# A change to a kernel

A Trainium2 kernel in Tile. Each change is traced through the code before it is run; then its result is given, and at the end why.

## The inputs

From the reference program:

~~~python
D_MODEL = 1024
BATCH = 1
SEQ = 1024
DEPTH = 1
D_PLE = 256
D_FF = 2816
NH_M = 4
DV_M = D_MODEL // 8
DK_M = DV_M // 2
CHUNK_M = 64
CONV_W = 4
NH_F = 8
DH_F = D_MODEL // 16
Q_BLOCK = 128
D_MIX = NH_M * DV_M + NH_F * DH_F
IN_SIZES = (2 * NH_M * DK_M, NH_M * DV_M, NH_M * DV_M, 2 * NH_M,
            NH_F * DH_F, NH_F * DH_F, NH_F * DH_F, NH_F)
N_IN = sum(IN_SIZES)
EPS = 1e-6
MLSTM_F_BIAS = 3.0
FOX_F_BIAS = 2.0
kernel_name = "hymba_mlstm_fox_macaron"
_drawn_inputs = setup_inputs
def setup_inputs(seed: int = 0) -> dict:
    key = jax.random.key(seed)
    ks = jax.random.split(key, 24)
    f32 = jnp.float32
    def nrm(k, shape, fan_in):
        return jax.random.normal(k, shape, f32) * fan_in ** -0.5
    def gain(k, n):
        return 1.0 + 0.02 * jax.random.normal(k, (DEPTH, n), f32)
    b_gates = jnp.concatenate(
        [0.1 * jax.random.normal(ks[9], (DEPTH, NH_M), f32),
         MLSTM_F_BIAS + 0.1 * jax.random.normal(ks[10], (DEPTH, NH_M), f32)], axis=-1)
    return {
        "x": jax.random.normal(ks[0], (BATCH, SEQ, D_MODEL), f32),
        "p": jax.random.normal(ks[1], (DEPTH, BATCH, SEQ, D_PLE), f32),
        "ffn1_norm": gain(ks[2], D_MODEL),
        "ffn1_w_gate": nrm(ks[3], (DEPTH, D_MODEL, D_FF), D_MODEL),
        "ffn1_w_up": nrm(ks[4], (DEPTH, D_MODEL, D_FF), D_MODEL),
        "ffn1_w_down": nrm(ks[5], (DEPTH, D_FF, D_MODEL), D_FF),
        "mix_norm": gain(ks[6], D_MODEL),
        "w_in": nrm(ks[7], (DEPTH, D_MODEL, N_IN), D_MODEL),
        "conv_qk": nrm(ks[8], (DEPTH, CONV_W, 2 * NH_M * DK_M), CONV_W),
        "b_mlstm_gates": b_gates,
        "b_fox_f": FOX_F_BIAS + 0.1 * jax.random.normal(ks[11], (DEPTH, NH_F), f32),
        "mlstm_out_norm": gain(ks[12], NH_M * DV_M),
        "fox_out_norm": gain(ks[13], NH_F * DH_F),
        "w_out": nrm(ks[14], (DEPTH, D_MIX, D_MODEL), D_MIX),
        "ffn2_norm": gain(ks[15], D_MODEL),
        "ffn2_w_gate": nrm(ks[16], (DEPTH, D_MODEL, D_FF), D_MODEL),
        "ffn2_w_up": nrm(ks[17], (DEPTH, D_MODEL, D_FF), D_MODEL),
        "ffn2_w_down": nrm(ks[18], (DEPTH, D_FF, D_MODEL), D_FF),
        "ple_gate_norm": gain(ks[19], D_MODEL),
        "w_ple_gate": nrm(ks[20], (DEPTH, D_MODEL, D_MODEL), D_MODEL),
        "w_ple_proj": nrm(ks[21], (DEPTH, D_PLE, D_MODEL), D_PLE),
        "ple_proj_norm": gain(ks[22], D_MODEL),
        "final_norm": 1.0 + 0.02 * jax.random.normal(ks[23], (D_MODEL,), f32),
    }
def setup_inputs(seed=0):
    import zlib
    import numpy as np
    out = dict(_drawn_inputs(seed))
    spreads = {}
    factors = {'ffn1_norm': 5.541,
     'mix_norm': 2.888,
     'mlstm_out_norm': 58.832,
     'fox_out_norm': 35.842,
     'ffn2_norm': 8.0,
     'ple_gate_norm': 64.0,
     'ple_proj_norm': 60.92,
     'final_norm': 8.47}
    for name, (base, spread) in spreads.items():
        noise = np.random.default_rng([zlib.crc32(name.encode()), seed]).standard_normal(out[name].shape)
        drawn = base * np.exp(spread * noise) if base else spread * noise
        out[name] = __import__('jax').numpy.asarray(drawn.astype(out[name].dtype))
    for name, factor in factors.items():
        out[name] = (out[name] * factor).astype(out[name].dtype)
    return out
~~~

## The kernel

This version passes the check below. Parts that the changes do not touch are left out, as marked.

~~~python
import itertools
from contextlib import ExitStack
import concourse.bass as bass
import concourse.tile as tile
from concourse import mybir
from concourse._compat import with_exitstack
from concourse.masks import make_identity
F32 = mybir.dt.float32
F32R = mybir.dt.float32r
AF = mybir.ActivationFunctionType
ALU = mybir.AluOpType
AX = mybir.AxisListType
PSUM = bass.MemoryType.PSUM
P = 128
S = 1024
# ... lines 16 to 23 left out
class Net:
    def __init__(self, ctx, tc):
# ... lines 26 to 31 left out
        self.rp = pool("rp", bufs=4)
        self.wp = pool("wp", bufs=4)
        self.xp = pool("xp", bufs=4)
# ... lines 35 to 42 left out
        self.tD = self.dp.tile([P, 3, 4, 512], F32, tag="tD", name="tD")
# ... lines 44 to 49 left out
        r = self.rp.tile([P, KT, P], F32, tag="raw", name="raw")
# ... lines 51 to 53 left out
        r = self.rp.tile([P, D], F32, tag="raw", name="raw")
        self.nc.sync.dma_start(out=r, in_=w[r0:r0 + P, :])
        return r
    def split(self, raw, pool=None, tag="w", aside=False, bufs=None):
        pool = pool or self.wp
        shape = list(raw.shape)
        hi, lo = (pool.tile(shape, F32R, tag=tag + n, name=tag + n, **({"bufs": bufs} if bufs else {})) for n in ("hi", "lo"))
        self.split_from(hi, lo, raw, aside)
        return hi, lo
    def split2(self, raw, aside=False):
        return [self.split(raw[:, 4 * j:4 * j + 4, :], aside=aside) for j in range(2)]
    def row_bcast(self, row, name):
        t = self.rp.tile([P, row.shape[-1]], F32, tag="raw", name=name)
        self.nc.sync.dma_start(out=t, in_=row.partition_broadcast(P))
        return t
    def acc(self, name="acc"):
        return self.ps.tile([P, 512], F32, tag="acc", name=name, bufs=1)
# ... lines 71 to 80 left out
    def split_from(self, hi, lo, src, aside=False):
        self.nc.scalar.copy(out=hi, in_=src)
# ... lines 83 to 95 left out
        return tuple(self.xp.tile([P, 4, 512], F32R, tag=t, name=t) for t in ("xhi", "xlo"))
    def new_xt(self):
        return [[self.xunit() for _ in range(2)] for _ in range(2)]
    def normer(self, src, gain, dst):
        nc = self.nc
        queue = []
        def rows(i):
            xn = self.rp.tile([P, D], F32, tag="raw", name="xn")
            self.norm_rows(src(i), gain, xn)
            queue.append((i, xn))
        def transposes():
            i, xn = queue.pop(0)
            for b, (hi, lo) in enumerate(dst(i)):
                pt = self.tr()
                for j in range(4):
                    k = 4 * b + j
                    nc.tensor.transpose(pt[:, j, :], xn[:, k * P:(k + 1) * P], self.ident)
                self.split_from(hi, lo, pt)
        def step(i):
            rows(i)
            if i:
                transposes()
        step.rows, step.next = rows, transposes
        return step
    def into(self, xt):
        def dst(i):
            c = (i % 4) * P
            return [[t[:, :, c:c + P] for t in u] for u in xt[i // 4]]
        return dst
    def turned(self, B, rows):
        if "ps" in B:
            pt = B["ps"].tile([P, 512], F32, tag="pp", name="pt", bufs=5).rearrange("p (a b) -> p a b", a=4)
        else:
            pt = self.tr()
        for j in range(4):
            self.nc.tensor.transpose(pt[:, j, :], rows[:, j * P:(j + 1) * P], self.ident)
        return pt
    def wino_normer(self, src, gain, B, rows, bufs):
        nc = self.nc
        queue, kept = [], []
        def step(i):
            if i < bufs[1]:
                xn = rows.tile([P, D], F32, tag="xk", name="xn", bufs=bufs[1])
                kept.append(xn)
            else:
                xn = rows.tile([P, D], F32, tag="xn", name="xn", bufs=bufs[0])
            self.norm_rows(src(i), gain[0], xn)
            o = None
            if i >= 4 and i - 4 < bufs[1]:
                o = kept.pop(0)
            elif i >= 4:
                o = self.rp.tile([P, D], F32, tag="raw", name="xo")
                nc.sync.dma_start(out=o, in_=self.xnD[:, i - 4, :])
            queue.append((i, xn, o))
            if i:
                finish()
        def finish():
            i, xn, o = queue.pop(0)
            c = (i % 4) * P
            put = lambda name, src: self.split_from(B[name][0][:, :, c:c + P], B[name][1][:, :, c:c + P], src)
            quad = lambda t, b: t[:, b * 512:b * 512 + 512].rearrange("p (a c) -> p a c", a=4)
            pa = self.turned(B, xn[:, 0:512])
            pb = self.turned(B, xn[:, 512:1024])
            a, b = quad(xn, 0), quad(xn, 1)
            if i < 4:
# ... lines 161 to 167 stand in the diff
            oa, ob = quad(o, 0), quad(o, 1)
            sub = lambda d, x, y, e=nc.vector: e.tensor_tensor(out=d, in0=x, in1=y, op=ALU.subtract)
            sub(a, pa, oa)
            put("B22", pb)
            sub(b, pb, a)
            put("T1", a)
# ... lines 174 to 180 stand in the diff
        hi, lo = B[name]
        for k in range(4):
            self.nc.scalar.copy(out=hi[:, k, :], in_=lo[:, k, :].bitcast(F32))
# ... lines 184 to 190 stand in the diff
            def blk(t, k):
                if t not in st:
                    st[t] = self.raw_cols(w, (m + (t == "b")) * P)
                return st[t][:, 4 * k:4 * k + 4, :]
            def comb(name, x, y, op):
                st[name] = pools["tmp"].tile([P, 4, P], F32, tag="S", name=name, bufs=3)
                nc.vector.tensor_tensor(out=st[name], in0=x(), in1=y(), op=op)
                return st[name]
            a0 = "a0" if m == 0 else "a"
            A11, A12, A21, A22 = (lambda: blk("a", 0)), (lambda: blk("a", 1)), (lambda: blk("b", 0)), (lambda: blk("b", 1))
            S1 = lambda: comb("S1", A21, A22, ALU.add)
            S3 = lambda: comb("S3", A11, A21, ALU.subtract)
            def S2():
                return st["S2"] if "S2" in st else comb("S2", lambda: st["S1"], A11, ALU.subtract)
            def S4():
                S2()
                return comb("S4", A12, lambda: st["S2"], ALU.subtract)
            t2k = lambda name, tag, bufs=2: pools["tmp"].tile([P, 512], F32, tag=tag, name=name, bufs=bufs)
            add = lambda d, x, y: nc.vector.tensor_tensor(out=d, in0=x, in1=y, op=ALU.add)
            def slot(r, c):
                if which == 1:
                    return t2k("t", "u" if c else "t")
                if c not in s:
                    s[c] = pools["tmp"].tile([P, 2, 512], F32, tag="s", name="s")
                s[r, c] = s[c][:, r, :]
                return s[r, c]
            def out(r, c, x, y, t):
                if y is not None:
                    add(t, x, y)
                    x = t
                if which == 0:
                    nc.scalar.activation(out=t, in_=x, func=AF.Silu)
                    return
                nc.vector.tensor_tensor(out=t, in0=x, in1=s[r, c], op=ALU.mult)
                st["H", r, c] = t
                hidden(r, c)
            def hidden(r, c):
                def put(j, x):
                    nc.sync.dma_start(out=self.hidD[:, ORDER.index(j), m // 2, :], in_=x)
                def sub(d, x, y):
                    nc.vector.tensor_tensor(out=d, in0=x, in1=y, op=ALU.subtract)
                t = st["H", r, c]
                if (r, c) == (1, 0):
                    put(2, t)
                    x = pools["x"].tile([P, 512], F32, tag="x", name="x")
                    sub(x, t, st["H", 0, 0])
                    put(3, x)
                    return
                if r == c:
                    put(1 + 3 * r, t)
                if ("H", 0, 1) in st and ("H", 1, 1) in st:
                    x = pools["x"].tile([P, 512], F32, tag="x", name="x")
                    h0, h1, h2 = st["H", 0, 0], st["H", 0, 1], st["H", 1, 1]
                    sub(x, h0, h1)
                    put(7, x)
                    add(h1, h1, h2)
                    put(5, h1)
                    sub(h0, h1, h0)
                    put(6, h0)
            def block01():
                if "C" in st and "U2" in st:
                    out(0, 1, st["C"], st["U2"], st["U2"])
            def after(n, acc):
                if n == 1:
                    st["u"] = t2k("p1", "p1", 1)
                    nc.scalar.copy(out=st["u"], in_=acc)
                elif n == 2:
                    out(0, 0, acc, st["u"], slot(0, 0))
                elif n == 5:
                    st["t5"] = slot(1, 1)
                    nc.scalar.copy(out=st["t5"], in_=acc)
                elif n == 3:
                    st["C"] = acc
                    block01()
                elif n == 6:
                    st["U2"] = slot(0, 1)
                    nc.scalar.copy(out=st["U2"], in_=acc)
                    block01()
                elif n == 7:
                    out(1, 1, acc, st["t5"], st["t5"])
                else:
                    out(1, 0, acc, None, slot(1, 0))
            def op(n, left, right):
                def prep():
                    if right in ("T2", "T3", "T4"):
                        st[n] = self.split(left(), pools["x"], "v", bufs=2)
                    else:
                        st[n] = self.split(left())
                def run():
                    bank = {6: 1, 7: 1, 4: 1, 3: 5}.get(n, n)
                    if bank == n:
                        st["acc", n] = pools["ps"].tile([P, 512], F32, tag="pp", name="pp", bufs=5)
                    acc = st["acc", bank]
                    (ah, al), (bh, bl) = st[n], B[right]
                    for k in range(4):
# ... lines 286 to 291 stand in the diff
            s = {}
            both = pair(m, 0, s), pair(m, 1, s)
            if m == 0:
                ops += [x[n] for n in (1, 2, 5, 3, 6, 7, 4) for x in both]
            else:
                ops += [x[n] for x in both for n in (1, 5, 6, 2, 7, 3, 4)]
        early, ahead = 4, 2
        done = ran = 0
        def prep(n):
            nonlocal done
            while done < min(n, len(ops)):
                ops[done][0]()
                done += 1
        def products(hi=len(ops)):
            nonlocal ran
            while ran < hi:
                if ran >= early:
                    prep(ran + 1 + ahead)
# ... lines 310 to 316 stand in the diff
        W = {}
        def weights(name, tiles):
            c, n = int(name[0]) - 1, int(name[1]) - 1
            W[name] = [tiles[q // 4][:, q % 4, :] for q in range(NQ)]
            for b, t in enumerate(tiles):
                q, e = 4 * b, min(4 * b + 4, NQ)
                nc.sync.dma_start(out=t[:, :e - q, :], in_=wv[c][:, q:e, n * 512:n * 512 + 512])
                yield
        xs = [t.bitcast(F32) for _ in range(3) for t in self.xunit()]
        run_all(weights("11", xs[:3]))
        sh, sl = self.xunit()
        units = [(j, q) for j in ORDER + (8,) for q in range(NQ)]
        raws, ops, p, T4 = {}, {}, {}, {}
        def quarter(c, dt=F32R):
            return p["dn"].tile([P, 4, 512], dt, tag=f"w{c}", name="w", bufs=3 + c)
        def fetch(j, q):
            e = min(q + 2, NQ)
            if j in (4, 8):
                t = p["dn"].tile([P, 2, 256], F32, tag="ar", name="ar", bufs=2)
                nc.sync.dma_start(out=t[:, :e - q, :], in_=self.hidD[:, 6, q:e, (j == 8) * 256:(j == 8) * 256 + 256])
                raws[j, q], raws[j, q + 1] = t[:, :e - q, :], None
            else:
                t = self.rp.tile([P, 2, 512], F32, tag="raw", name="ar")
                nc.sync.dma_start(out=t[:, :e - q, :], in_=self.hidD[:, ORDER.index(j), q:e, :])
                for x in range(q, e):
                    raws[j, x] = t[:, x - q, :]
        def prep(n):
            j, q = units[n]
            for u in units[n:n + 3]:
                if u not in raws:
                    fetch(*u)
            raw = raws.pop((j, q))
            w = lambda name: W[name][q]
            sub = lambda d, x, y: nc.vector.tensor_tensor(out=w(d), in0=w(x), in1=w(y), op=ALU.subtract)
            if j in (4, 8):
                if raw is not None:
                    e = raw.shape[1]
                    p["a"] = [p["dn"].tile([P, 2, 256], F32R, tag=t, name=t, bufs=2) for t in ("ah", "al")]
                    self.split_from(*(t[:, :e, :] for t in p["a"]), raw)
                if j == 4:
                    if q % 4 == 0:
                        p["t4"] = [quarter(c) for c in (0, 1)]
                    T4[q] = [t[:, q % 4, :] for t in p["t4"]]
                    self.split_from(T4[q][0], T4[q][1], W["22"][q])
                ops[n] = [t[:, q % 2, :] for t in p["a"]], T4[q]
                return
            if j == 5:
                sub("11", "12", "11")
            elif j == 6:
                sub("11", "22", "11")
            a = self.split(raw.rearrange("p (a c) -> p a c", a=4))
            a = [t.rearrange("p a c -> p (a c)") for t in a]
            b = sh[:, n % 4, :], sl[:, n % 4, :]
            self.split_from(b[0], b[1], w({1: "11", 2: "21", 5: "11", 3: "22", 6: "11", 7: "12"}[j]))
            if j == 3:
                sub("12", "22", "12")
            elif j == 6:
                sub("22", "21", "11")
            ops[n] = a, b
        yield
        done = 2
        for n in range(done):
            prep(n)
        yield
        with tc.tile_pool(reuse_waits="tile", name="dn", bufs=1, side="right") as dn, \
# ... lines 382 to 390 left out
            def evict(j, i):
                a = acc[i]
                if j == 1:
                    nc.scalar.copy(out=u[i], in_=a)
                    return lambda: upd(i, 0, u[i])
                elif j in (2, 3):
                    upd(i, j == 3, a)
                elif j == 5:
                    upd(4 + i, 1, a)
                    upd(i, 1, a)
                elif j == 6:
                    nc.vector.tensor_tensor(out=u[i], in0=a, in1=u[i], op=ALU.add)
                    return lambda: upd(i, 1, u[i])
                elif j == 7:
# ... lines 405 to 408 left out
            for n, (j, q) in enumerate(units):
                while done < min(n + 3, len(units)):
                    prep(done)
# ... lines 412 to 414 left out
                (ah, al), (bh, bl) = ops.pop(n)
                tiles = {4: (0, 1), 8: (2, 3)}.get(j, range(4))
                rest = []
                for x, i in enumerate(tiles):
# ... lines 419 to 422 left out
                    if q == NQ - 1:
                        rest.append(evict(j, i))
# ... lines 425 to 429 left out
    def ffn(self, h, gain, w_gate, w_up, w_down, norms, hook, bufs, rest, early=False, release=None, home=None):
        back = home or (lambda i: self.hD[:, i, :])
        B = {n: self.xunit() for n in ("B11", "B21", "B22", "T1")}
        pools = {}
        prepare, products = self.swiglu(B, w_gate, w_up, pools)
        with ExitStack() as ctx:
# ... lines 436 to 439 left out
            with ExitStack() as rows:
                h[NT - 2:] = self.residual(rows)
                g = []
                load_gain = lambda: g.append(self.row_bcast(gain, "gain"))
                step = self.wino_normer(lambda i: h[i], g, B, pool("nr", rows, bufs=1, side="right"), bufs)
                if early:
                    working()
                norms(step, prepare, products, pools, load_gain)
                if not early:
                    working()
                    products(2)
                step.last()
                products(4)
                prepare(8)
                if home is None:
                    for i in (NT - 2, NT - 1):
                        self.nc.sync.dma_start(out=back(i), in_=h[i])
            if release:
                release()
            pools["x"] = xb = pool("xb", bufs=1, side="right")
            for n in ("T2", "T3", "T4"):
                B[n] = tuple(xb.tile([P, 4, 512], F32R, tag=n + t, name=n + t) for t in ("hi", "lo"))
                self.nc.sync.dma_start(out=B[n][1].bitcast(F32), in_=self.tD[:, int(n[1]) - 2, :, :])
            for n, name in enumerate(("T2", "T3", "T4")):
                products(6 + n)
                self.wino_rest(B, name)
            down = self.down(h, w_down, hook)
            products(products.total - 6)
            next(down)
            products(products.total - 2)
            next(down)
            products()
        h[NT - 2:] = self.residual(rest)
        for i in (NT - 2, NT - 1):
            self.nc.sync.dma_start(out=h[i], in_=back(i))
        run_all(down)
    def ple_rows(self, p, w_proj, ps):
        nc = self.nc
        with self.tc.tile_pool(reuse_waits="tile", name="pe", bufs=1, side="right") as pe:
            def rows(i):
                pt = self.tr()
                for k in range(2):
                    nc.tensor.transpose(pt[:, k, :], pr[i][:, k * P:(k + 1) * P], self.ident)
                ph, pl = (pe.tile([P, 2, P], F32R, tag=n, name=n, bufs=2) for n in ("ph", "pl"))
                self.split_from(ph, pl, pt[:, 0:2])
                return ph, pl
            pv = p.rearrange("(i p) d -> p i d", p=P)
            pr, raw = {}, []
            def load_p(lo, hi):
                t = self.rp.tile([P, hi - lo, DPLE], F32, tag="raw", name="pr")
                nc.sync.dma_start(out=t, in_=pv[:, lo:hi, :])
                for i in range(lo, hi):
                    pr[i] = t[:, i - lo, :]
            load_p(0, 1)
            raw.append(self.raw_rows(w_proj, 0))
            yield
            raw.append(self.raw_rows(w_proj, P))
            nxt = rows(0)
            w = [self.split(raw[0], pe, "wp0")]
            yield
            load_p(1, 4)
            w.append(self.split(raw[1], pe, "wp1"))
            yield
            load_p(4, 8)
            yield
            for i in range(NT):
                ph, pl = nxt
                if i + 1 < NT:
                    nxt = rows(i + 1)
                o = self.rp.tile([P, D], F32, tag="raw", name="pp")
                for nh in range(2):
                    cs = slice(nh * 512, nh * 512 + 512)
# ... lines 512 to 518 stand in the diff
def weave(main, fill, frac):
    a = b = 0.0
    live = True
    for cost in main:
        if cost is None:
            b += next(fill, 0.0) or 0.0
            continue
        a += cost
        while live and b < frac * a:
            cost = next(fill, -1)
            if cost is None:
                break
            live = cost != -1
            b += cost
    for cost in fill:
        assert cost is not None
def proj_stream(N, w, xt, jobs, bank=None, begun=None, aside=False):
    def get(j):
        c = jobs[j][0]
        return N.split2(N.raw_cols(w, c) if isinstance(c, int) else c(), aside)
    nxt = begun or get(0)
    for j, (_, sink, ready) in enumerate(jobs):
        cur = nxt
        while ready is not None and not ready():
            yield None
        if begun and j == 0:
            sink(0, None)
            if len(jobs) > 1:
                nxt = get(1)
        for half in range(1 if begun and j == 0 else 0, 2):
            acc = bank() if bank else N.acc("pj")
            for k in range(KT):
                (hi, lo), (xh, xl), j4 = cur[k // 4], xt[half][k // 4], k % 4
                N.mm3(acc, hi[:, j4, :], lo[:, j4, :], xh[:, j4, :], xl[:, j4, :], k == 0, k == KT - 1)
                yield 0.65
            if half == 0 and j + 1 < len(jobs):
                nxt = get(j + 1)
            sink(half, acc)
def run_all(gen):
    for _ in gen:
        pass
C_MQK, C_MV, C_MO, C_MIF, C_FQ, C_FK, C_FV, C_FF = 0, 512, 1024, 1536, 1544, 2056, 2568, 3080
NCH = 8
BIG = -(2.0 ** 100)
class Mix:
    def __init__(self, N, a):
        self.N, self.tc, self.nc = N, N.tc, N.nc
        self.a = a
        self.w = a["w_in"][0]
    def consts(self, pool):
        nc, N = self.nc, self.N
        self.ident_r = pool.tile([P, P], F32R, tag="ident_r", name="ident_r")
        nc.vector.tensor_copy(out=self.ident_r, in_=N.ident)
        m = N.rp.tile([P, P], F32, tag="raw", name="mask")
        nc.vector.memset(m, 0.0)
        nc.gpsimd.affine_select(out=m, in_=m, pattern=[[-1, P]], compare_op=ALU.is_ge, fill=BIG, base=0,
                                channel_multiplier=1)
        self.mask_r = pool.tile([P, P], F32R, tag="mask_r", name="mask_r")
        nc.vector.tensor_copy(out=self.mask_r, in_=m)
        rows = N.rp.tile([24, P], F32, tag="raw", name="prow")
        nc.sync.dma_start(out=rows[0:16, :], in_=self.a["conv_qk"][0].rearrange("j (c p) -> (j c) p", p=P))
        nc.sync.dma_start(out=rows[16:20, :], in_=self.a["mlstm_out_norm"][0].rearrange("(c p) -> c p", p=P))
        nc.sync.dma_start(out=rows[20:24, :], in_=self.a["fox_out_norm"][0].rearrange("(c p) -> c p", p=P))
# ... lines 582 to 585 left out
    def begin(self, xt):
# ... lines 587 to 589 left out
        for j, w in enumerate(self.begun):
# ... lines 591 to 595 left out
            o = N.rp.tile([P, 512], F32, tag="raw", name="begun")
            nc.scalar.copy(out=o, in_=acc)
# ... lines 598 to 600 left out
        raw = N.rp.tile([P, KT, P], F32, tag="raw", name="raw_g")
# ... lines 602 to 607 left out
    def gates(self, xt, keep, gp, bank):
# ... lines 609 to 634 left out
        B = t("A")
# ... lines 636 to 641 left out
        nc.scalar.copy(out=lf0[z], in_=lf[32:36])
        nc.scalar.copy(out=b0[z], in_=B[32:36])
# ... lines 644 to 667 left out
        nc.scalar.copy(out=X[z], in_=e[z])
# ... lines 669 to 691 left out
        ch, cl, nh, nl = (t(n, F32R) for n in ("T1", "T2", "T3", "lf"))
# ... lines 693 to 695 left out
        nc.vector.tensor_scalar(out=nh[f], in0=ch[f].bitcast(F32), scalar1=-1.0, scalar2=None, op0=ALU.mult)
        nc.vector.tensor_scalar(out=nl[f], in0=cl[f].bitcast(F32), scalar1=-1.0, scalar2=None, op0=ALU.mult)
        for j, src in enumerate((ch, cl, nh, nl)):
# ... lines 699 to 711 left out
    def mlstm(self, xt, keep):
        nc, N = self.nc, self.N
        with ExitStack() as ctx:
# ... lines 715 to 724 left out
            def qk_sink(ct):
                def sink(half, acc):
# ... lines 727 to 733 left out
                    else:
                        nc.scalar.copy(out=zh, in_=acc)
# ... lines 736 to 745 left out
            def v_sink(hd):
                def sink(half, acc):
                    vt = mt.tile([P, 512], F32, tag="vt", name="vt")
                    nc.scalar.copy(out=vt, in_=acc)
                    turned.append((vt, half, hd))
# ... lines 751 to 757 left out
            def o_sink(hd):
                def sink(half, acc):
                    nc.scalar.copy(out=G1[:, hd, half * 512:half * 512 + 512], in_=acc)
                    if half == 1 and hd % 2 == 1:
                        nc.scalar.activation(out=G1[:, hd - 1:hd + 1, :], in_=G1[:, hd - 1:hd + 1, :], func=AF.Sigmoid)
                        opened.append(hd // 2)
# ... lines 764 to 879 left out
    def put_y(self, pool, k, half, src, gain=None, bufs=2, tags=("yhi", "ylo")):
# ... lines 881 to 887 left out
        cs = slice(half * 512, half * 512 + 512)
        nc.sync.dma_start(out=N.yD[:, k, 0, cs], in_=hi.bitcast(F32))
        nc.sync.dma_start(out=N.yD[:, k, 1, cs], in_=lo.bitcast(F32))
    def fox(self, xt, xw):
        nc, N = self.nc, self.N
        mm = nc.tensor.matmul
        with self.tc.tile_pool(reuse_waits="tile", name="xk", bufs=1) as xk, self.tc.tile_pool(reuse_waits="tile", name="xt", bufs=2) as xq, \
# ... lines 895 to 897 left out
            for s in range(NSET):
# ... lines 899 to 901 left out
                sets.append((q1, k1, q2, k2))
            V = {}
            def q_sink(p):
                def sink(half, acc):
                    cs = slice(half * 512, half * 512 + 512)
                    for a in range(2):
# ... lines 908 to 912 left out
                        nc.scalar.mul(out=q1[src, cs], in_=acc[src], mul=0.125)
                        nc.vector.scalar_tensor_tensor(out=q1[lo, cs], in0=acc[src], scalar=0.125,
                                                       in1=q1[src, cs].bitcast(F32), op0=ALU.mult, op1=ALU.subtract)
# ... lines 916 to 918 left out
            def k_sink(p):
                def sink(half, acc):
                    cs = slice(half * 512, half * 512 + 512)
                    for a in range(2):
# ... lines 923 to 927 left out
                        nc.scalar.copy(out=k1[src, cs], in_=acc[src])
                        if half == 1:
                            nc.sync.dma_start(out=k1[lo, :].bitcast(F32), in_=k1[src, :].bitcast(F32))
                        nc.vector.tensor_tensor(out=k2[0:64, cs], in0=acc[src], in1=k1[src, cs].bitcast(F32), op=ALU.subtract)
# ... lines 932 to 934 left out
            def v_sink(p):
                def sink(half, acc):
# ... lines 937 to 939 left out
                    nc.scalar.copy(out=vt, in_=acc)
                    later(1, lambda: back(vt, half))
                def back(vt, half):
# ... lines 943 to 947 left out
                    nc.scalar.copy(out=vv[:, :, 0:4:3, :], in_=pv)
# ... lines 949 to 955 left out
            def scores(hd, qb):
# ... lines 957 to 959 left out
                for i in (2 * qb, 2 * qb + 1):
# ... lines 961 to 965 left out
                    for s, (s0, s1) in enumerate(segs):
                        ps = xps.tile([P, 512], F32, tag="S", name="sc", bufs=3)[:, 0:s1 - s0]
# ... lines 968 to 973 left out
                        sc.append(ps)
# ... lines 975 to 983 left out
                    pm.append(pr)
                    yield 0.1 + 2 * n * 0.00043
                return pm
            def values(hd, qb, pm):
                p, a = divmod(hd, 2)
                ot = xps.tile([P, 256], F32, tag="ot", name="ot")
                def products(jj, th, tl):
# ... lines 991 to 998 left out
                    if last:
                        cs = slice(qb * 256, qb * 256 + 256)
                        hi, lo = slice(64 * a, 64 * a + 64), slice(64 - 64 * a, 128 - 64 * a)
                        tmp = xq.tile([P, 256], F32, tag="tmp", name="tmp", bufs=1)
                        nc.scalar.copy(out=tmp[hi], in_=ot[lo])
                        nc.vector.tensor_tensor(out=O[p][hi, cs], in0=ot[hi], in1=tmp[hi], op=ALU.add)
# ... lines 1005 to 1008 left out
                for jj in range(qb + 1):
# ... lines 1010 to 1022 left out
                    later(3, lambda jj=jj, th=th, tl=tl: products(jj, th, tl))
                    yield 0.45 + tick()
            steps, queue = [0], []
            def later(n, fn):
                queue.append((steps[0] + n, fn))
# ... lines 1028 to 1080 left out
            bank = lambda: xps.tile([P, 512], F32, tag="S", name="pj", bufs=3)
            run_all(proj_stream(N, self.w, xt, jobs(0), bank))
            self.wf = []
            def weights():
                k = len(self.wf)
                if k < 4 and done["head"] >= 6 + k // 2:
# ... lines 1087 to 1089 left out
                    self.wf.append(w)
            banks = itertools.cycle((lambda: xps.tile([P, 512], F32, tag="acc", name="acc"), N.acc))
# ... lines 1092 to 1099 left out
    def out_m(self, between, bank):
# ... lines 1101 to 1103 left out
        for half in range(2):
            cs = slice(half * 512, half * 512 + 512)
            for part in range(2):
                nc.sync.dma_start(out=y[half][part].bitcast(F32), in_=N.yD[:, 0:4, part, cs])
        for k in range(4):
            raw = N.raw_rows(self.a["w_out"][0], k * P)
            for nh in range(2):
                N.split_from(w[nh][0][:, k, :], w[nh][1][:, k, :], raw[:, nh * 512:nh * 512 + 512], True)
        for i in range(NT):
            hr = N.rp.tile([P, D], F32, tag="raw", name="hr")
# ... lines 1114 to 1116 left out
            for nh in range(2):
                cs = slice(nh * 512, nh * 512 + 512)
                acc = bank()
                for k in range(4):
                    N.mm3(acc, yh[:, k, ts], yl[:, k, ts], w[nh][0][:, k, :], w[nh][1][:, k, :], k == 0, k == 3)
                    yield 1.05
                nc.vector.tensor_tensor(out=hr[:, cs], in0=acc, in1=hr[:, cs], op=ALU.add)
            nc.sync.dma_start(out=N.hD[:, i, :], in_=hr)
            between()
    def out_f(self, h, after):
        nc, N = self.nc, self.N
        with self.tc.tile_pool(reuse_waits="tile", name="wo", bufs=1) as wo, self.tc.tile_pool(reuse_waits="tile", name="wops", bufs=1, space=PSUM) as ps:
            y = []
            def load_y():
                c = len(y) * 256
                y.append([wo.tile([P, 4, 256], F32R, tag=t, name=t, bufs=2) for t in ("yfh", "yfl")])
# ... lines 1133 to 1135 left out
            for i in range(NT):
# ... lines 1137 to 1140 left out
                for nh in range(2):
                    cs = slice(nh * 512, nh * 512 + 512)
                    acc = ps.tile([P, 512], F32, tag="o", name="acc", bufs=4)
                    (yh, yl) = y[i // 2]
                    for k, (wh, wl) in enumerate(self.wf):
                        N.mm3(acc, yh[:, k, ts], yl[:, k, ts], wh[:, cs], wl[:, cs], k == 0, k == 3)
                    nc.vector.tensor_tensor(out=h[i][:, cs], in0=acc, in1=h[i][:, cs], op=ALU.add)
                after(i)
def embed(N, h, w, proj_norm, final_norm, out, xg):
    nc, tc = N.nc, N.tc
    with tc.tile_pool(reuse_waits="tile", name="pg", bufs=1) as pg, tc.tile_pool(reuse_waits="tile", name="pps", bufs=1, space=PSUM) as ps:
# ... lines 1152 to 1155 left out
        for i in range(NT):
            t = N.rp.tile([P, D], F32, tag="raw", name="t")
            nc.sync.dma_start(out=t, in_=N.ppD[:, i, :])
            ss = N.sp.tile([P, 1], F32, tag="ss", name="ss")
            o = pg.tile([P, D], F32, tag="o", name="o", bufs=2)
            nc.scalar.activation(out=o, in_=t, func=AF.Square, accum_out=ss)
            v = N.sp.tile([P, 1], F32, tag="v", name="v")
            nc.vector.tensor_scalar(out=v, in0=ss, scalar1=1.0 / D, scalar2=EPS, op0=ALU.mult, op1=ALU.add)
            r = N.rsqrt(v)
            nc.vector.scalar_tensor_tensor(out=t, in0=t, scalar=r, in1=g_proj, op0=ALU.mult, op1=ALU.mult)
            xi = xg(i)
            last = i == NT - 1
            s2 = N.sp.tile([P, 2], F32, tag="dn2", name="s2")
            for nh in range(2):
                if nh == 1:
                    xg(i, True)
                cs = slice(nh * 512, nh * 512 + 512)
                acc = ps.tile([P, 512], F32, tag="g", name="g", bufs=3)
                for k in range(KT):
                    (hi, lo), (wh, wl), j4 = xi[k // 4], w[k // 4][nh], k % 4
                    N.mm3(acc, hi[:, j4, :], lo[:, j4, :], wh[:, j4, :], wl[:, j4, :], k == 0, k == KT - 1)
                s = N.rp.tile([P, 512], F32, tag="raw", name="s")
                nc.scalar.activation(out=s, in_=acc, func=AF.Sigmoid)
                nc.vector.tensor_tensor(out=s, in0=s, in1=t[:, cs], op=ALU.mult)
                nc.vector.tensor_tensor(out=h[i][:, cs], in0=s, in1=h[i][:, cs], op=ALU.add)
                nc.scalar.activation(out=o[:, cs], in_=h[i][:, cs], func=AF.Square, accum_out=s2[:, nh:nh + 1])
                if last:
                    nc.vector.tensor_tensor(out=t[:, cs], in0=h[i][:, cs], in1=g_fin[:, cs], op=ALU.mult)
            v = N.sp.tile([P, 1], F32, tag="v", name="v")
            nc.vector.tensor_tensor(out=v, in0=s2[:, 0:1], in1=s2[:, 1:2], op=ALU.add)
            nc.vector.tensor_scalar(out=v, in0=v, scalar1=1.0 / D, scalar2=EPS, op0=ALU.mult, op1=ALU.add)
            r = N.rsqrt(v)
            for nh in range(2):
                cs = slice(nh * 512, nh * 512 + 512)
                if last and nh == 0:
                    nc.scalar.mul(out=o[:, cs], in_=t[:, cs], mul=r)
                elif last:
                    nc.vector.tensor_scalar(out=o[:, cs], in0=t[:, cs], scalar1=r, scalar2=None, op0=ALU.mult)
                else:
                    nc.vector.scalar_tensor_tensor(out=o[:, cs], in0=h[i][:, cs], scalar=r, in1=g_fin[:, cs],
                                                   op0=ALU.mult, op1=ALU.mult)
                nc.sync.dma_start(out=out[i * P:(i + 1) * P, cs], in_=o[:, cs])
@with_exitstack
def layer(ctx, tc, x, p, ffn1_norm, ffn1_w_gate, ffn1_w_up, ffn1_w_down, mix_norm, w_in, conv_qk,
          b_mlstm_gates, b_fox_f, mlstm_out_norm, fox_out_norm, w_out, ffn2_norm, ffn2_w_gate, ffn2_w_up,
          ffn2_w_down, ple_gate_norm, w_ple_gate, w_ple_proj, ple_proj_norm, final_norm, out):
    nc = tc.nc
    N = Net(ctx, tc)
    M = Mix(N, dict(w_in=w_in, conv_qk=conv_qk, b_mlstm_gates=b_mlstm_gates, b_fox_f=b_fox_f,
                    mlstm_out_norm=mlstm_out_norm, fox_out_norm=fox_out_norm, w_out=w_out))
    xv = x[0].rearrange("(i p) d -> p i d", p=P)
    with tc.tile_pool(reuse_waits="tile", name="h1", bufs=1) as hp, ExitStack() as end:
        h = [hp.tile([P, D], F32, tag=f"h{i}", name="h") for i in range(NT - 2)] + [None, None]
        rows = lambda i: h[i]
        def norms(step, prepare, products, pools, gain):
            fill = N.ple_rows(p[0, 0], w_ple_proj[0], pools["ps"])
            load = lambda i: nc.sync.dma_start(out=h[i], in_=xv[:, i, :])
            next(fill)
            load(0)
            next(fill)
            gain()
            load(1)
            next(fill)
            for i in range(2, 4):
                load(i)
            next(fill)
# ... lines 1222 to 1228 stand in the diff
                elif c == "f":
# ... lines 1230 to 1235 stand in the diff
            for _ in fill:
                pass
        state = {}
        def hook(j, q):
            store = lambda i: nc.sync.dma_start(out=N.hD[:, i, :], in_=h[i])
            if j == 7 and q < 4:
                store(q)
            if (j, q) == (7, 4):
                M.consts(N.cp)
            if (j, q) == (7, 7):
                state["gm"] = N.row_bcast(mix_norm[0], "gm")
            if (j, q) == (4, 0):
                state["xt"] = N.new_xt()
                state["step"] = N.normer(rows, state["gm"], N.into(state["xt"]))
            steps = {(4, 1): 0, (4, 4): 1, (4, 8): 2, (8, 0): 3, (8, 3): 4, (8, 6): 5}
            if (j, q) in steps:
                state["step"](steps[j, q])
            if j == 8 and q < 2:
                store(4 + q)
            if (j, q) == (8, 8):
                state["begun"] = M.begin(state["xt"])
                next(state["begun"])
            if (j, q) == (8, NQ - 1):
                state["step"](6)
                store(6)
                next(state["begun"])
                state["step"](7)
                store(7)
                for _ in range(13):
                    next(state["begun"])
        N.ffn(h, ffn1_norm[0], ffn1_w_gate[0], ffn1_w_up[0], ffn1_w_down[0], norms, hook, (4, 4), end, True, home=lambda i: xv[:, i, :])
        xt = state["xt"]
        state["step"].next()
        run_all(state["begun"])
    with tc.tile_pool(reuse_waits="tile", name="keep", bufs=1) as keep:
        M.mlstm(xt, keep)
    late = ExitStack()
    M.fox(xt, late.enter_context(tc.tile_pool(reuse_waits="tile", name="xw", bufs=1, side="right")))
    hp = ctx.enter_context(tc.tile_pool(reuse_waits="tile", name="h2", bufs=1))
    h = [hp.tile([P, D], F32, tag=f"h{i}", name="h") for i in range(NT - 2)] + [None, None]
    rows = lambda i: h[i]
    xs, wg, state = {}, [], {}
    def new_xg(i):
        xs[i] = [tuple(N.wp.tile([P, 4, P], F32R, tag=t, name="g" + t) for t in ("whi", "wlo")) for _ in range(2)]
        return xs[i]
    def gate_weight(k):
        if k % 4 == 0:
            wg.append([N.xunit() for _ in range(2)])
        raw = N.raw_rows(w_ple_gate[0], k * P)
        for nh in range(2):
            wh, wl = wg[k // 4][nh]
            N.split_from(wh[:, k % 4, :], wl[:, k % 4, :], raw[:, nh * 512:nh * 512 + 512])
    def hook(j, q):
        if (j, q) == (7, 0):
            state["step"] = N.normer(rows, N.row_bcast(ple_gate_norm[0], "gpl"), new_xg)
        at = {(7, 2): 0, (7, 4): 1, (7, 6): 2, (7, 8): 3, (8, 0): 4, (8, 2): 5, (8, 4): 6, (8, 6): 7}
        if (j, q) in at:
            gate_weight(at[j, q])
        if j == 8 and q in (7, 9):
            state["step"].rows(q // 9)
    def norms(step, prepare, products, pools, gain):
        gain()
        def each(i):
# ... lines 1299 to 1304 stand in the diff
        step = state["step"]
        if between:
            if i + 1 < NT:
                step.next()
            return
        if i == 0:
            step.next()
        if i + 2 < NT:
            step.rows(i + 2)
        return xs[i]
    embed(N, h, wg, ple_proj_norm[0], final_norm, out[0], next_xg)
_INS = ["x", "p", "ffn1_norm", "ffn1_w_gate", "ffn1_w_up", "ffn1_w_down", "mix_norm", "w_in", "conv_qk",
        "b_mlstm_gates", "b_fox_f", "mlstm_out_norm", "fox_out_norm", "w_out", "ffn2_norm", "ffn2_w_gate",
        "ffn2_w_up", "ffn2_w_down", "ple_gate_norm", "w_ple_gate", "w_ple_proj", "ple_proj_norm", "final_norm"]
def kernel(**inputs):
    import numpy as np
    import concourse.bacc as bacc
    from concourse.bass_utils import run_bass_kernel_spmd
    nc = bacc.Bacc("TRN2", target_bir_lowering=False, num_devices=1)
    arrays, args = {}, []
    for name in _INS:
        a = np.ascontiguousarray(inputs[name])
        arrays[f"in_{name}_dram"] = a
        args.append(nc.dram_tensor(f"in_{name}_dram", a.shape, mybir.dt.from_np(a.dtype), kind="ExternalInput").ap())
    out = nc.dram_tensor("out_0_dram", (1, S, D), F32, kind="ExternalOutput").ap()
    with tile.TileContext(nc) as tc:
        layer(tc, *args, out)
    r = run_bass_kernel_spmd(nc, [arrays], core_ids=[0])
    return r.results[0]["out_0_dram"]
~~~

## The check

Each version is built for the chip and then run in the instruction-level simulator with its race detector on. The run must end, and the outputs must be finite and agree with the reference within bounds. A version can fail by a data race, a semaphore race, a deadlock, NaN or inf, wrong values, a read of memory that it has not written, or a refusal by the build. The simulator fills memory that was never written with NaN and refuses most reads of bytes that still belong to an earlier tile. Tile gives a tile its slot at its first write; tiles of one tag take their slots in the order in which the code first writes them, while other ready work may be reordered; a deadlock over slots is found when the kernel is built.

## Change 1, to the kernel above

~~~diff
--- before.py
+++ after.py
@@ -161,7 +161,7 @@
                 put("B11", pa)
                 put("B21", pb)
                 nc.scalar.copy(out=a, in_=pa)
-                nc.scalar.copy(out=b, in_=pb)
+                nc.vector.tensor_copy(out=b, in_=pb)
                 if i >= bufs[1]:
                     nc.sync.dma_start(out=self.xnD[:, i, :], in_=xn)
                 return
@@ -174,7 +174,7 @@
             sub(oa, b, oa, nc.gpsimd)
             sub(ob, ob, b, nc.gpsimd)
             for n, t in enumerate((b, oa, ob)):
-                (nc.gpsimd if n else nc.sync).dma_start(out=self.tD[:, n, :, c:c + P], in_=t)
+                nc.sync.dma_start(out=self.tD[:, n, :, c:c + P], in_=t)
         step.last = finish
         return step
     def wino_rest(self, B, name):
@@ -184,7 +184,7 @@
             self.nc.vector.tensor_tensor(out=lo[:, k, :], in0=lo[:, k, :].bitcast(F32), in1=hi[:, k, :].bitcast(F32), op=ALU.subtract)
     def swiglu(self, B, w_gate, w_up, pools):
         nc = self.nc
-        ops = []
+        ops, early_loads = [], []
         def pair(m, which, s):
             w = (w_gate, w_up)[which]
             st = {}
@@ -286,6 +286,7 @@
                         self.mm3(acc, ah[:, k, :], al[:, k, :], bh[:, k, :], bl[:, k, :], k == 0 and bank == n, k == 3, bank != n)
                     after(n, acc)
                 return prep, run
+            early_loads.append(lambda t: blk(t, 0))
             return {1: op(1, lambda: blk(a0, 0), "B11"), 2: op(2, lambda: blk(a0, 1), "B21"), 5: op(5, S1, "T1"), 3: op(3, S4, "B22"),
                     6: op(6, S2, "T2"), 7: op(7, S3, "T3"), 4: op(4, A22, "T4")}
         for m in range(0, DFF // P, 2):
@@ -310,7 +311,13 @@
                 ops[ran][1]()
                 ran += 1
         products.total = len(ops)
-        return lambda n=early: prep(n), products
+        def fetch(t):
+            for load in early_loads[:2]:
+                load(t)
+        def prepare(n=early):
+            prep(n)
+        prepare.fetch = fetch
+        return prepare, products
     def down(self, h, w_down, hook):
         nc, tc = self.nc, self.tc
         wv = w_down.rearrange("(q c p) n -> c p q n", c=2, p=P)
@@ -512,7 +519,7 @@
                     acc = ps.tile([P, 512], F32, tag="pp", name="pp", bufs=5)
                     for k in range(2):
                         self.mm3(acc, ph[:, k, :], pl[:, k, :], w[k][0][:, cs], w[k][1][:, cs], k == 0, k == 1)
-                    nc.scalar.copy(out=o[:, cs], in_=acc)
+                    (nc.vector.tensor_copy if nh == 0 and i < 4 else nc.scalar.copy)(out=o[:, cs], in_=acc)
                     if nh == 1:
                         nc.sync.dma_start(out=self.ppD[:, i, :], in_=o)
                     yield
@@ -1222,7 +1229,7 @@
             for i in range(4, NT):
                 load(i)
             i, n = 0, 0
-            for c in "fffsfsfffffswfsffsffspfpfsfffps":
+            for c in "fffsfsfffffswfsffsffsbpfpfsfffps":
                 if c == "s":
                     step(i)
                     i += 1
@@ -1230,6 +1237,8 @@
                     next(fill, None)
                 elif c == "w":
                     prepare()
+                elif c in "ab":
+                    prepare.fetch(c)
                 else:
                     n += 1
                     products(n)
@@ -1299,6 +1308,8 @@
             if i == 2:
                 prepare()
             step(i)
+            if i in {5: 'b'}:
+                prepare.fetch({5: 'b'}[i])
         M.out_f(h, each)
     N.ffn(h, ffn2_norm[0], ffn2_w_gate[0], ffn2_w_up[0], ffn2_w_down[0], norms, hook, (2, 3), ctx, release=late.close)
     def next_xg(i, between=False):
~~~

### Trace

1. The diff, hunk by hunk.
- `finish`, i < 4: the copy of `pb` (PSUM) into `b` (second half of `xn`) moves from ScalarE to VectorE.
- `finish`, i >= 4: the stores of `oa` and `ob` into `tD` move from the gpsimd queue to sync.
- `swiglu`: a new list `early_loads`, one `lambda t: blk(t, 0)` per `pair`.
- `swiglu` return: `prep` is wrapped in `prepare`, with an attribute `fetch` that calls the first two loads.
- `ple_rows`: for nh 0 and i < 4 the copy of `acc` into `o` goes to VectorE.
- First `norms`: the string gains "b" after the sixth "s", and a branch for it.
- Second `norms`: `prepare.fetch('b')` after `step(5)`.
Touched: the rp tag "raw" (4 slots), PSUM "pp" and "tr" readers, DRAM `xnD`, `tD` and `ppD`.

2. `nc.vector.tensor_copy(out=b, in_=pb)`. `b` is `quad(xn, 1)`, [P,4,128] F32 in SBUF; `pb` is [P,4,128] F32 in PSUM. The Trainium skill's PSUM page lets VectorE read PSUM, and there is one PSUM input only. Does the write destroy rows that a transpose has yet to read? Both `turned` calls come earlier in program order and read `xn`, so the write after read is tracked by Tile. Other readers of the bank are those of `put("B21", pb)`; the PSUM page makes two engines in one bank a collision, and Tile orders same-bank accesses of two engines within a tile. `xnD` is stored after both copies, and that store depends on both. An F32 copy leaves the values as they were.

3. `nc.sync.dma_start(out=self.tD[:, n, :, c:c + P], in_=t)` for n = 0, 1, 2. Source and destination are F32, so there is no cast to forbid the hardware path. The destination has 128 partitions with four runs of 512 bytes each, so few descriptors per engine. `oa` and `ob` are written by `sub(oa, b, oa, nc.gpsimd)` and `sub(ob, ob, b, nc.gpsimd)`; the stores must now wait across engines, and Tile generates that wait from the read after write. Could a sync DMA blocked here hold up something the gpsimd subtraction needs? The subtraction needs `o` and `b`. `o` comes from `kept`, or from the `xo` load, which is issued in `step` before the corresponding `finish`. `b` comes from VectorE and `pb`. Nothing that is emitted later on sync feeds them. The readers of `tD` in `ffn` carry a dependency on the DRAM tile, so no queue order is relied upon.

4. `early_loads`. In `pair`, `m` and `st` are locals of the call, so each lambda keeps its own. The call order is `both = pair(m, 0, s), pair(m, 1, s)` with m = 0 first; `early_loads[:2]` are therefore gate and up of m = 0. `blk("b", 0)` stores `self.raw_cols(w, (0 + 1) * P)` in `st["b"]`. Later `A21` and `A22` find `"b"` in `st` and read the same tile: same columns, same name, loaded once. `prepare()` still preps 4, and `prepare(8)` passes n. The inner `prep` of `op` does not shadow the outer one at that scope. `fetch` is bound before it is used.

5. Slots of "raw" in the first FFN: does holding two tiles early starve the four slots? `ple_rows` takes raw tiles for `pr`, the two weights, and one `o` per i; `gain` also holds one until the norm of row 7. The tile of `load_p(4, 8)` stays until `rows(7)`. With gain, that tile and both "b" tiles all live, an `o` would find no slot, so the position of "b" decides.

The four explicit `next(fill)` calls end at the yield after `load_p(4, 8)`. After that, "f" number 2i+1 does `rows(i+1)` and the nh 0 half of row i, and number 2i+2 the other half with the store. `rows(7)` thus belongs to f number 13, and the store of `o` for i = 6 to number 14.

6. The string, counted: "fff" 3, s0, "f" 4, s1, "fffff" 9, s2, w, "f" 10, s3, "ff" 12, s4, "ff" 14, s5, b, p, "f" 15, p, "f" 16, s6, "fff", p, s7. So "b" comes after f 14. By then the last reader of the `load_p(4, 8)` tile is emitted, and so is the store of o(6). Live at "b": gain only, apart from tiles whose remaining accessors are already emitted. The two new tiles bring it to 3. f 15 takes o(7) as the fourth, and f 16 stores it and frees it. The remaining "f" and the drain loop find the generator exhausted.

For `xo` in this FFN: `bufs` is (4, 4), so `i - 4 < 4` holds for i = 4..7 and no raw tile is taken. The a0 tiles were taken at "w" and consumed by the splits of ops 1 and 2.

7. Then `prepare(8)` preps ops 4..7: 5 gate, 5 up, 3 gate, 3 up. 5 uses `S1` from "b" alone. 3 uses `S4`, which calls `S2`, reading `A11` through key "a": one new raw tile per pair. Live: b gate, b up, a gate, a up, that is 4, the same set that the order of preps demands without the early fetch. Do the two "a" tiles find slots? o(7) is freed by its store, and gain after the norm of row 7. Both are emitted before, and neither needs a later raw tile. No cycle.

8. Second FFN. gain is loaded first. `each(2)` runs `prepare()`: two a0 tiles, freed by the splits. `each(5)` fetches two: live 3. `bufs` is (2, 3): rows 4, 5, 6 use `kept`, and row 7 has 7 - 4 = 3, not below 3, so `xo` takes the fourth slot. Its uses end with `finish` for row 7 in `step.last()`, which comes before `prepare(8)`. The `xo` load needs `xnD[:, 3, :]`, stored in `finish` for row 3, during step 4. Then gain's and `xo`'s slots go to the two "a" tiles. Could `xo` wait for a "b" tile, which stays live past `prepare(8)`? No, since 3 + 1 = 4.

The body of `norm_rows` and lines 1137 to 1140 are left out; printed `out_f` lines use `wo` and `h`, not rp.

9. Does a fetch DMA block sync in a circle? It waits only for slots released by instructions already emitted: transposes, splits and earlier stores. The first writes of tag "raw" keep code order, and for the fetched tiles every release needed precedes its claimant.

10. `(nc.vector.tensor_copy if nh == 0 and i < 4 else nc.scalar.copy)(out=o[:, cs], in_=acc)`: both calls take `out` and `in_`. `acc` is a whole F32 bank in PSUM, `o` F32 in SBUF. `ppD` is stored when nh is 1, from all of `o`; Tile waits for VectorE's half as well as ScalarE's. The "pp" bank is released after whichever engine reads it.

11. In the branch `elif c in "ab"`, "s", "f" and "w" are tested earlier, and "p" falls through to `else`, so only "b" reaches it. The `products` counts 1, 2, 3 stay below `early` = 4, as the added character does not change n.

12. Weighing: the arithmetic is the same operations on the same bytes, and every moved access lies on tiles that Tile tracks. The riskiest new access is the early pair of "raw" tiles, at exactly four live slots with o(7) in the first FFN and `xo` in the second. It is closed by the "b" standing after f 14, when `rows(7)` has consumed the `pr` tile, and by `step.last()` preceding `prepare(8)`. What remains is the unseen body of `norm_rows`. The forecast is a pass.

Verdict before the run: it passes the check (chance of passing: 88 in 100).

### Result

The version passed the check.

## Why change 1 passed

A near version deadlocked:

~~~text
DeadlockException: Deadlock detected!
Tile pp_403 (needed by I-411, InstTensorCopy from kernel.py::522) is waiting for a slot of tag 'raw' of pool 'rp' (bufs=4); all of that tag's slots are held by raw_355, raw_357, raw_359, raw_361.
Tile xhi_3736 (needed by I-3742, InstDMACopy from kernel.py::330) is waiting for a slot of tag 'xhi' (without tag= or offset=, a tile's tag is its name) of pool 'xp' (bufs=4); all of that tag's slots are held by xhi_103, xhi_105, xhi_107, xhi_109.
[cut]
~~~

From that version to this one:

~~~diff
--- before.py
+++ after.py
@@ -162,5 +162,5 @@
                 put("B21", pb)
                 nc.scalar.copy(out=a, in_=pa)
-                nc.scalar.copy(out=b, in_=pb)
+                nc.vector.tensor_copy(out=b, in_=pb)
                 if i >= bufs[1]:
                     nc.sync.dma_start(out=self.xnD[:, i, :], in_=xn)
@@ -312,10 +312,10 @@
                 ran += 1
         products.total = len(ops)
+        def fetch(t):
+            for load in early_loads[:2]:
+                load(t)
         def prepare(n=early):
             prep(n)
-            for t in "ba"[:len(early_loads)]:
-                for load in early_loads[:2]:
-                    load(t)
-            early_loads.clear()
+        prepare.fetch = fetch
         return prepare, products
     def down(self, h, w_down, hook):
@@ -520,5 +520,5 @@
                     for k in range(2):
                         self.mm3(acc, ph[:, k, :], pl[:, k, :], w[k][0][:, cs], w[k][1][:, cs], k == 0, k == 1)
-                    nc.scalar.copy(out=o[:, cs], in_=acc)
+                    (nc.vector.tensor_copy if nh == 0 and i < 4 else nc.scalar.copy)(out=o[:, cs], in_=acc)
                     if nh == 1:
                         nc.sync.dma_start(out=self.ppD[:, i, :], in_=o)
@@ -1230,5 +1230,5 @@
                 load(i)
             i, n = 0, 0
-            for c in "fffsfsfffffswfsffsffspfpfsfffps":
+            for c in "fffsfsfffffswfsffsffsbpfpfsfffps":
                 if c == "s":
                     step(i)
@@ -1238,4 +1238,6 @@
                 elif c == "w":
                     prepare()
+                elif c in "ab":
+                    prepare.fetch(c)
                 else:
                     n += 1
@@ -1307,4 +1309,6 @@
                 prepare()
             step(i)
+            if i in {5: 'b'}:
+                prepare.fetch({5: 'b'}[i])
         M.out_f(h, each)
     N.ffn(h, ffn2_norm[0], ffn2_w_gate[0], ffn2_w_up[0], ffn2_w_down[0], norms, hook, (2, 3), ctx, release=late.close)
~~~

The weak place is tag "raw", with four slots shared by the early weight blocks, `gain`, `pr` and the `o` tiles of `ple_rows`.

In the near version `prepare()` ran at "w" and looped over `"ba"`, loading both keys for gate and up: four tiles, likely raw_355, raw_357, raw_359, raw_361. They are freed only by the combines and splits of later ops. "w" stands after the ninth "f", so rows 5 to 7 of `ple_rows` still need an `o` each. The message names pp_403, the copy into `o`, as waiting for a slot of "raw" held by those four. The blocks' later uses sit behind products whose "pp" banks come after those of rows 5 and 6 of `ple_rows`, so nothing frees a slot. The second waiting tile, xhi_3736, is likely a consequence.

Here `prepare.fetch = fetch` splits the load from `prepare`, and "b" alone is fetched, after the fourteenth "f". Two tiles plus `gain` leave one slot for the last `o`, whose store comes two "f" later. The key "a" tiles are taken only by the later prep. The four-slot rule comes from the code and message.

On a chip. No chip run of this version is shown, and a pass in the simulator leaves that open.

The trace in hindsight. The forecast was right. Steps 5 to 7 decided it: fourteen "f" before "b", rows 0 to 6 of `ple_rows` stored, `gain` plus two blocks live, the last `o` as fourth. These counts recompute. The near run's holders include neither `gain` nor the `load_p(4, 8)` tile, so work likely ran ahead and freed them there; step 5's count in code order was cautious. "b" at "w" alone is not run. Steps 8 and 12 leaned on the unseen body of `norm_rows` and the left-out lines of `out_f`; the pass settles that doubt for the simulator.

To carry over. When a change loads tiles early from a shared tag, count the slots they hold until their last reader against every tile of that tag that the code writes in between, at the exact place of the load.
